# A change to a kernel

A Trainium2 kernel in raw Bass. Each change is traced through the code before it is run; then its result is given, and at the end why.

## The inputs

From the reference program:

~~~python
D_MODEL = 2048
BATCH = 1
SEQ = 128
DEPTH = 1
DEC_BATCH = 1
DEC_SEQ = 512
PAST_LEN = 128
GRID_W = 64
D_RNN = 1024
RNN_BLOCKS = 8
RNN_BS = D_RNN // RNN_BLOCKS
CONV_W = 4
CONV_LEFT = 2
LRU_C = 8.0
N_HEADS = 8
HD = 64
VD = 2 * HD
QK_W = N_HEADS * 2 * HD
ATT_W = N_HEADS * VD
Q_BLOCK = 128
ROPE_BASE = 10000.0
ROPE_AXIS_DIM = HD // 2
N_EXPERTS = 16
D_EXPERT = 1024
EC_FACTOR = 2
EPS = 1e-6
IN_COLS = 2 * D_RNN + 2 * QK_W + ATT_W + 2 * D_MODEL
SPLITS = (D_RNN, 2 * D_RNN, 2 * D_RNN + QK_W, 2 * D_RNN + 2 * QK_W, 2 * D_RNN + 2 * QK_W + ATT_W)
kernel_name = 'hybrid_diffusion_rglru_diffattn_ec'
~~~

The reference program's inputs, by name, type and shape:

~~~text
x_prompt: float32 [1, 128, 2048]
x_sample: float32 [1, 512, 2048]
cache_k: float32 [1, 1, 128, 8, 128]
cache_v: float32 [1, 1, 128, 8, 128]
state_rnn: float32 [1, 1, 2, 1024]
c: float32 [1, 2048]
c_ctx: float32 [2048]
w_mod: float32 [1, 2048, 12288]
b_mod: float32 [1, 12288]
g_pre1: float32 [1, 2048]
g_post1: float32 [1, 2048]
g_pre2: float32 [1, 2048]
g_post2: float32 [1, 2048]
w_in: float32 [1, 2048, 9216]
conv_w: float32 [1, 4, 1024]
conv_b: float32 [1, 1024]
lru_wr: float32 [1, 2, 8, 128, 128]
lru_br: float32 [1, 2, 1024]
lru_wi: float32 [1, 2, 8, 128, 128]
lru_bi: float32 [1, 2, 1024]
lru_lam: float32 [1, 2, 1024]
lam_q1: float32 [1, 64]
lam_k1: float32 [1, 64]
lam_q2: float32 [1, 64]
lam_k2: float32 [1, 64]
g_sub: float32 [1, 128]
w_a_out: float32 [1, 1024, 2048]
w_b_out: float32 [1, 1024, 2048]
w_o: float32 [1, 2048, 2048]
w_router: float32 [1, 2048, 16]
w_e_gate: float32 [1, 16, 2048, 1024]
w_e_up: float32 [1, 16, 2048, 1024]
w_e_down: float32 [1, 16, 1024, 2048]
~~~

## The kernel

This version passes the check below. Parts that the changes do not touch are left out, as marked.

~~~python
from contextlib import ExitStack
import numpy as np
import concourse.bass as bass
from concourse import mybir
F32 = mybir.dt.float32
F32R = mybir.dt.float32r
U32 = mybir.dt.uint32
ALU = mybir.AluOpType
ACT = mybir.ActivationFunctionType
AX = mybir.AxisListType
P = 128
D = 2048
N_LAT, N_CTX = 512, 128
N_TOK = N_LAT + N_CTX
TT = N_TOK // P
HALF = N_TOK // 2
KT = D // P
# ... lines 18 to 22 left out
NE = 16
D_EXP = 1024
CAP_LAT, CAP_CTX = 2 * N_LAT // NE, 2 * N_CTX // NE
CAP = CAP_LAT + CAP_CTX
# ... lines 27 to 34 left out
NEH = 3
NSLOT = 8
UNITS = 24
# ... lines 38 to 75 left out
def trunk(nc, a, out_ctx, out_lat, out_k, out_v, out_state):
    ctx = ExitStack()
    with ctx:
        base = -(-nc.sbuf_base // 64) * 64
        top = {"at": base}
        def at(name, shape, dt, offset):
            size = int(np.prod(shape[1:])) * 4
            assert offset % 32 == 0 and offset + size <= nc.sbuf_usable_end, (name, offset, size)
            return nc.alloc_sbuf_tensor_at(name, shape, dt, offset=offset)
# ... lines 85 to 92 left out
        UB = D * 4
# ... lines 94 to 98 left out
        ra, rb = area(KT * N_TOK * 4), area(KT * N_TOK * 4)
        hi = at("hi", [P, KT, N_TOK], F32R, ra)
        lo = at("lo", [P, KT, N_TOK], F32R, rb)
        ident = at("ident", [P, P], F32, area(P * 4))
# ... lines 103 to 105 left out
        misc = at("misc", [P, 32], F32, area(128))
        stats = at("stats", [P, 64], F32, area(256))
        state_col = at("state_col", [P, 2 * NB], F32, area(64))
        eps_col, lam_col, gsub_col, ones_col = (misc[:, i:i + 1] for i in range(4))
# ... lines 110 to 120 left out
        zT = at("zT", [P, KT, N_TOK], F32, rb)
        x_in = at("x_in", [P, TT, D], F32, ra)
        xT = at("xT", [P, KT, N_TOK], F32, rb)
# ... lines 124 to 185 left out
        lg = misc[:, 8:24]
# ... lines 187 to 189 left out
        late = s0 + TT * UB + 6016
        VL = at("vec_rows2", [P, 2, D], F32, late)
# ... lines 192 to 194 left out
        loA = at("loA", [P, KT, NA], F32R, rb)
        loB = at("loB", [P, KT, NB_], F32R, rb + KT * NA * 4)
        x_t = at("x_t", [P, 2, D], F32, ra + KT * NB_ * 4)
        shift = at("shift", [P, D], F32, ra + KT * NB_ * 4 + 2 * UB)
        x2T = [at("x2T_a", [P, KT, P], F32, rb), at("x2T_b", [P, KT, P], F32, ra + KT * NB_ * 4 + UB)]
        x2T_pair = at("x2T_pair", [P, KT, 2 * P], F32, ra)
        logit_rows = at("logit_rows", [P, 2 * P], F32, rb)
        lg2 = at("lg2", [P, 2, NE], F32, rb + 1024)
        aff2 = at("aff2", [P, 2, NE], F32, rb + 1024 + 128)
        h2 = at("h2", [P, 2, D], F32, rb + UB)
        junk_a = at("junk_a", [P, 512], F32, s0)
        part_rows = at("part_rows", [P, P], F32, rb)
        junk_b = at("junk_b", [P, 512], F32, rb + 2048)
# ... lines 208 to 211 left out
        T = place(s0 + TT * D * 4, [("aff", [P, 16], F32), ("affT", [NE, N_TOK], F32), ("vals", [NE, CAP], F32),
                                    ("idx", [NE, CAP], U32), ("idx_f", [NE, CAP], F32), ("wr", [P, KT, NE], F32),
# ... lines 214 to 216 left out
                                    ("val_e", [P, 1], F32), ("idx_e", [P, 1], U32)])
        vals_a = at("vals_a", [NE, CAP_LAT], F32, PLACED["wr"])
        idx_a = at("idx_a", [NE, CAP_LAT], U32, PLACED["wr"] + 256)
        idxf_a = at("idxf_a", [NE, CAP_LAT], F32, PLACED["wr"] + 512)
        pick = at("pick", [NE, CAP_LAT], F32, PLACED["wr"] + 768)
# ... lines 222 to 227 left out
        eb = split_at + 2 * NEH * UB
        E = place(eb, [("xs", [P, D], F32), ("ye", [P, D], F32), ("hid", [P, D_EXP], F32)])
        xs_hi = at("xs_hi", [P, KT, P], F32R, eb + 20480)
        xs_lo = at("xs_lo", [P, KT, P], F32R, eb + 20480 + KT * P * 4)
        hid_hi = at("hid_hi", [P, 8, P], F32R, eb + 20480 + 2 * KT * P * 4)
        hid_lo = at("hid_lo", [P, 8, P], F32R, late + UB + 192)
        raw2_at = rb + 2 * UB
        assert eb + 20480 + 2 * KT * P * 4 + 8 * P * 4 <= raw2_at and (late + UB + 192 - eb) % (P * 4) == 0
        raw2 = at("raw2", [P, 3, D], F32, raw2_at)
        assert raw2_at + 3 * UB <= rb + KT * N_TOK * 4
        raw3 = at("raw3", [P, D], F32, late)
        junk2 = at("junk2", [P, D], F32, rb)
        gained = at("gained", [P, TT, D], F32, split_at)
        y_split = at("y_split", [P, D], F32R, eb)
        ramp = at("ramp", [P, N_LAT], F32, PLACED["wr"])
        assert PLACED["swr"] == PLACED["wr"] + 1024 and PLACED["sm"] >= PLACED["wr"] + 2048
# ... lines 244 to 251 stand in the diff
        ps = ctx.enter_context(nc.psum_tensor("ps", [P, 8, 512], F32))
        d_mod = dram("d_mod", [2, 6 * D])
        d_proj = dram("d_proj", [72 * P, N_TOK])
        d_v = dram("d_v", [N_TOK, D_RNN])
        d_z = dram("d_z", [KT * P, N_TOK])
        d_vec = dram("d_vec", [6, D])
        d_h2 = dram("d_h2", [N_TOK, D])
# ... lines 259 to 263 left out
        halves_used = sem("halves_used")
# ... lines 265 to 267 left out
        S = {n: sem(n) for n in (
# ... lines 269 to 288 left out
            "idx_ready", "gathered", "xsT_done", "xs_hi_done", "xs_lo_done", "silu_done", "up_half", "hid_done", "hidT_done",
            "hidT_hi", "hidT_lo", "val_set", "ye_ready", "scattered", "g2_loaded",
            "y_out", "passed", "v_free", "turns0_loaded",
            "stage_free", "g_stage_free", "k_new_free", "o_n_free", "ye_free")}
        LATER = {"state_turned": ("rows_turned", 2), "state_row": ("cols_ready", 1), "state_stored": ("c_loaded", 48),
                 "rrows_turned": ("rows3_turned", 8), "bias_in": ("lam_val", 1), "bias_out": ("lam_spread", 1),
                 "swr_ready": ("a1_ready", 4), "o_squared": ("o_sq", NH), "rcols_ready": ("prm_set", NH),
                 "rs1_sum": ("small_dve", 2 + 2 * NH), "rs1_sqrt": ("small_act", 2), "f_sqrt": ("sqrt_x", TT),
                 "y_done": ("x2_ready", TT + 2), "pdT_hi": ("tok_hi", KT), "v_hi": ("mod_summed", 4), "v_lo": ("tok_lo", KT),
                 "qk_hi": ("xt_act", 2 * TT), "qk_lo": ("xt_dve", 2 * TT),
                 "part_taken": ("xt_act", 2 * TT + 2 * NH), "logit_summed": ("xt_dve", 2 * TT + 2 * NH),
                 "pad_set": ("prm_set", NH + 1),
# ... lines 301 to 307 stand in the diff
        CREDIT = {"mod_used": KT, "m_row_ready": 1, "bank_taken": TT, "v_free": 1, "in_taken": 2, "stage_free": 2,
                  "gate_taken": 2, "g_stage_free": 2, "k_new_free": 1, "o_ready": 1, "o_n_free": 1, "pdT_taken": 1,
                  "mix_done": 2, "ye_ready": 4, "ye_free": 1}
        def give(eng, *names):
            for n in names:
                eng.sem_inc(S[n], CREDIT[n])
        def wait(eng, name, value):
            eng.wait_ge(S[name], value + (LATER[name][1] if name in LATER else CREDIT.get(name, 0)))
        def used(n):
            return 2 * n + 2 * NHL
        def half_of(p):
            return slice(p * 1024, (p + 1) * 1024)
        def gate_slot(j):
            return j % 2
        def split_hi(act, quad, j, fine=False, slot=None):
# ... lines 323 to 326 left out
            for p in range(2 if fine else 1):
                act.wait_ge(halves_used, 2 * u + (p + 1 if fine else 2))
                s = half_of(p) if fine else slice(0, D)
                act.activation(w_hi[:, j % NHL, s], raw[:, slot, s], ACT.Copy).then_inc(hi_ready, 1 if fine else 2)
        def split_lo(dve, quad, j, fine=False, slot=None):
# ... lines 332 to 334 left out
            for p in range(2 if fine else 1):
                dve.wait_ge(hi_ready, 2 * u + (p + 1 if fine else 2))
                s = half_of(p) if fine else slice(0, D)
# ... lines 338 to 342 left out
        def f_slot(t):
            return raw_slot(F_UNIT + t)
        def f_loaded(t):
            j = (F_UNIT + t) % NSLOT
            return raw_loaded[j], (Q_EXP * INC if j < NRAW else 0) + (UNITS // NSLOT * NE + 1) * 16
        def unit_left(eng, k):
            eng.wait_ge(lo_ready, 2 * NRAW + 2 * (exp_unit(LAST, k) + 1))
# ... lines 350 to 352 left out
        def exp_loads(e, k):
            return (Q_EXP * INC if k % NSLOT < NRAW else 0) + (UNITS // NSLOT * e + k // NSLOT + 1) * 16
        def by_block(x):
            return x.rearrange("p (k n) -> p k n", n=CAP)
        def exp_unit(e, k):
            return Q_EXP * NRAW + e * UNITS + k
        def exp_split_hi(act, e, k):
            first = isinstance(e, int) and e == 0 and k < NEH
            act.wait_ge(raw_loaded[k % NSLOT], exp_loads(e, k))
            act.wait_ge(halves_used, used(Q_EXP * NRAW) if first else 2 * exp_unit(e, k))
            act.activation(we_hi[:, k % NEH, :], raw_slot(k), ACT.Copy).then_inc(hi_ready, 2)
        def exp_split_lo(dve, e, k):
            dve.wait_ge(hi_ready, 2 * exp_unit(e, k) + 2)
# ... lines 366 to 372 left out
        def v_split_hi(act, kq, fine):
            start_loaded(act, V_AT[kq])
            for p in range(2 if fine else 1):
                act.wait_ge(halves_used, 2 * (Q_V * NRAW + kq) + 2)
                s = half_of(p) if fine else slice(0, D)
                act.activation(w_hi[:, kq % NHL, s], raw[:, kq, s], ACT.Copy).then_inc(hi_ready, 1 if fine else 2)
# ... lines 379 to 382 left out
        def ab_banks(n, br):
            if n < 2:
                return ((slice(4, 6), slice(0, 2)), (slice(6, 8), slice(2, 4)))[n][br]
            return ((slice(4, 6), slice(6, 8)), (slice(0, 2), slice(2, 4)))[n % 2][br]
# ... lines 387 to 394 left out
        def o_bank_wait(eng, ps_, c, i):
# ... lines 396 to 398 left out
            else:
                eng.wait_ge(halves_used, used((Q_O + 4 * ps_ + c + 1) * 4))
# ... lines 401 to 404 left out
        def blocks(x):
            return x.rearrange("p (b n) -> p b n", b=4)
# ... lines 407 to 422 left out
        def _(sp):
# ... lines 424 to 498 left out
            sp.wait_ge(halves_used, used(Q_AB * 4))
            for i, ks in ((1, slice(6, NB)), (0, slice(NB, KT - 1))):
# ... lines 501 to 530 left out
            def expert(e):
                for k in range(UNITS):
                    u, first = exp_unit(e, k), isinstance(e, int) and k < NSLOT
# ... lines 534 to 537 left out
                    elif k == 4:
                        sp.wait_ge(halves_used, used(Q_EXP * 4))
# ... lines 540 to 554 left out
            for v in range(2):
                unit_left(sp, KT + v)
                sp.dma_start(G2[:, v, :], row(d_vec[4 + v:5 + v, :])).then_inc(S["g2_loaded"], 16)
            sp.wait_ge(S["scattered"], LAST * 16)
            for t in range(TT - 1):
                unit_left(sp, F_UNIT + t)
                sp.dma_start(f_slot(t), d_f[t * P:(t + 1) * P, :]).then_inc(f_loaded(t)[0], 16)
            wait(sp, "state_row", 1)
# ... lines 563 to 581 stand in the diff
            give(pool, "v_free", "stage_free", "g_stage_free", "k_new_free", "o_n_free", "ye_free")
            def plain():
                pool.sem_inc(S["passed"], 1)
            def stored(done, value, free):
                pool.wait_ge(S[done], value)
                pool.sem_inc(S[free], 1)
            def flat(x):
# ... lines 589 to 709 left out
            for i, (g, gain) in enumerate(((4, "g_pre2"), (2, "g_post1"), (5, "g_post2"))):
                for v in range(2):
                    sl = slice(32 * i + 16 * v, 32 * i + 16 * v + 16)
# ... lines 713 to 735 left out
            pool.wait_ge(halves_used, used((Q_O + 4) * 4))
# ... lines 737 to 768 left out
            def scatter(e):
                wait(pool, "ye_ready", 2 * e + 2)
                plain()
                pool.indirect_dma_start(d_f, bass.IndirectOffsetOnAxis(T["sidx"][0:CAP, 0:1], 0), E["ye"][0:CAP, :],
                                        None, compute_op=ALU.add).then_inc(S["scattered"], 16)
                stored("scattered", (e + 1) * 16, "ye_free")
            for x in (xs_hi, xs_lo, hid_hi, hid_lo):
                pool.memset(x[:, :, CAP:].bitcast(F32), 0.0).then_inc(S["pad_set"], 1)
# ... lines 777 to 780 left out
            wait(pool, "ye_ready", 2 * LAST + 2)
            plain()
            pool.indirect_dma_start(d_f, bass.IndirectOffsetOnAxis(T["sidx"][0:CAP_CTX, 0:1], 0), E["ye"][0:CAP_CTX, :],
                                    None, compute_op=ALU.add).then_inc(S["scattered"], 16)
        @block.scalar
        def _(act):
# ... lines 787 to 791 left out
            act.dma_start(ident[:], a["ident"]).then_inc(S["c_loaded"], 16)
# ... lines 793 to 813 left out
            def tokens(k):
# ... lines 815 to 818 left out
                act.activation(hi[:, k, :], xT[:, k, :], ACT.Copy).then_inc(S["tok_hi"], 1)
            def row_out(s):
# ... lines 821 to 823 left out
                act.activation(A["m_rows"][:, s % 2, :], ps[:, start_bank(s), :], ACT.Copy).then_inc(S["row_act"], 1)
# ... lines 825 to 850 left out
            act.activation(A["sp_b"][:], A["sp_a"][:], ACT.Exp, scale=-1.0).then_inc(S["small_act"], 1)
            for kq in range(4):
                split_hi(act, Q_V + 1, kq + 1)
            def gates_hi(n):
                wait(act, "xc_ready", n + 1)
                act.activation(xc_hi[:], C["xc"][:], ACT.Copy).then_inc(S["row_act"], 1)
                act.wait_ge(S["lruw_loaded"], n * 32 + 32)
                act.activation(lw_hi[:], C["lru_w"][:], ACT.Copy).then_inc(S["row_act"], 1)
            for u in range(32):
# ... lines 860 to 864 left out
                act.activation(stage[:, u % 2, 0:HALF], ps[:, 5, 0:HALF], ACT.Copy).then_inc(S["in_taken"], 1)
                act.wait_ge(halves_used, used(u + Q_IN * 4 + 1))
                act.activation(stage[:, u % 2, HALF:N_TOK], ps[:, 6, 0:HALF], ACT.Copy).then_inc(S["in_taken"], 1)
                if u % 8 == 6:
                    wait(act, "mod_used", (u // 8 + 1) * KT)
                    act.activation(acc_hi[:], mod_acc[:], ACT.Copy).then_inc(S["mod_hi"], 1)
            act.sem_inc(phase, 1)
            att = C["att"]
            def branch(k):
                brings = {0: (S["z_loaded0"], 16), 3: (S["z_loaded1"], 32), 6: (S["z_loaded1"], 48), NB: (S["z_loaded0"], 32)}
                if k == 0:
                    act.wait_ge(halves_used, used(Q_AB * 4))
# ... lines 877 to 880 left out
                act.activation(hi[:, k, :], z_tile(k), ACT.Copy).then_inc(S["split_in_hi"], 1)
            def ab_second_hi(p):
                act.wait_ge(raw_loaded[1], (Q_AB + 1) * INC)
                act.wait_ge(halves_used, used(Q_AB * 4))
                act.activation(w_hi[:, 1, half_of(p)], raw[:, 1, half_of(p)], ACT.Copy).then_inc(hi_ready, 1)
            def head(h, final):
                def take(j, half):
# ... lines 888 to 890 left out
                    else:
                        act.wait_ge(halves_used, used(h * 4 + Q_GATE * 4 + j + 1))
                    act.activation(C["g_stage"][:, j % 2, half * HALF:(half + 1) * HALF], ps[:, 5 + half, 0:HALF],
                                   ACT.Copy).then_inc(S["gate_taken"], 1)
# ... lines 895 to 906 left out
                def lru_root(d):
                    act.wait_ge(S["lru_q"], h * 2 + d + 1)
                    act.activation(L[f"lr{d}"][:], L[f"ld{d}"][:], ACT.Sqrt).then_inc(S["lru_sqrt"], 1)
                def exps(qt):
# ... lines 911 to 915 left out
                    for c in range(2):
# ... lines 917 to 921 left out
                        act.activation(dst, src, ACT.Exp, scale=ATT_SCALE, bias=att[:, i:i + 1],
                                       accum_out=att[:, 8 + i:9 + i]).then_inc(S["score_exp"], 1)
                def take_T(qt):
# ... lines 925 to 932 left out
                    else:
                        act.activation(pc_hi[:], ps[:, 4, 0:P], ACT.Copy).then_inc(S["pdT_hi"], 1)
# ... lines 935 to 941 left out
                act.activation(q_hi[:], C["q"][:], ACT.Copy).then_inc(S["qk_hi"], 1)
                act.wait_ge(S["kt_taken"], h * 2 + 2)
                act.activation(k_hi[:], C["k_all"][:], ACT.Copy).then_inc(S["qk_hi"], 1)
# ... lines 945 to 967 left out
                act.activation(v_hi[:], C["v"][:], ACT.Copy).then_inc(S["v_hi"], 1)
# ... lines 969 to 982 left out
                else:
                    ab_second_hi(0)
                    act.activation(misc[:, 4:5], eps_col, ACT.Sqrt)
                act.wait_ge(S["ms_done"], h + 1)
                for b, s in ((2, slice(0, N_LAT)), (3, slice(N_LAT, N_TOK))):
                    last = act.activation(rsd[:, s], ps[:, b, 0:s.stop - s.start], ACT.Sqrt, bias=eps_col)
# ... lines 989 to 1010 left out
            def mixed_hi(x, kq, cols):
                for k in range(4 * kq, 4 * kq + 4):
                    if x is hiA and (k == 0 or k >= KT - 2):
                        wait(act, "mix_done", max(k + 1, KT - 2))
                    act.activation(x[:, k, :], mix[:, k, cols], ACT.Copy).then_inc(S["split_in_hi"], 1)
            act.wait_ge(halves_used, used((Q_AB + 4) * 4))
            def squares(ps_, c):
                b, n = o_banks(ps_, c)
                for i in range(n):
# ... lines 1020 to 1025 left out
                    act.activation((junk_a, junk_b)[ps_][:], ps[:, b + i, :], ACT.Square,
                                   accum_out=stats[:, 16 + 4 * t + c:17 + 4 * t + c]).then_inc(S["o_squared"], 1)
            def first_root(ps_):
                wait(act, "rs1_sum", ps_ + 1)
                sl = (slice(42, 45), slice(40, 42))[ps_]
                act.activation(stats[:, sl], stats[:, sl], ACT.Sqrt, bias=eps_col, scale=1.0 / D
                               ).then_inc(S["rs1_sqrt"], 1)
            def square(q):
# ... lines 1034 to 1037 left out
                own.done(act.activation(h2[:, q % 2, :], t_out[:, t, :], ACT.Square, accum_out=stats[:, 48 + t:49 + t]))
                own.settle()
                act.activation(stats[:, 48 + t:49 + t], stats[:, 48 + t:49 + t], ACT.Sqrt, bias=eps_col, scale=1.0 / D
                               ).then_inc(S["x2_sqrt"], 1)
            def take_x2(q, banks, first=0):
                for g in range(first, 4):
                    ks = slice(4 * g, 4 * g + 4)
# ... lines 1045 to 1051 left out
                    act.activation(dst, ps[:, banks[g], :].rearrange("p (k n) -> p k n", k=4), ACT.Copy
                                   ).then_inc(S["x2T_taken"], 1)
            def exp_logits(q):
                act.wait_ge(S["logit_max"], q + 1)
                act.activation(T["aff"][:], lg, ACT.Exp, bias=T["sm"][:, 1:2],
                               accum_out=T["sm"][:, 2:3]).then_inc(S["logit_exp"], 1)
            for c in range(4):
                for kq in range(4):
                    if c == 0:
                        mixed_hi(hiA, kq, slice(NB_, N_TOK))
                    split_hi(act, Q_O + c, kq + 1)
                    if c == 0:
                        mixed_hi(hiB, kq, slice(0, NB_))
                squares(0, c)
            for c in range(4):
# ... lines 1067 to 1083 left out
                if c < 3:
                    act.wait_ge(S["logit_done"], c + 1)
                    act.activation(part_rows[:], ps[:, 6, 0:P], ACT.Copy).then_inc(S["part_taken"], 1)
                if 0 < c < 3:
                    exp_logits(c)
                if c == 3:
                    act.activation(misc[:, 4:5], eps_col, ACT.Sqrt)
# ... lines 1091 to 1097 left out
            act.activation(logit_rows[:], ps[:, 6, 0:2 * P], ACT.Copy).then_inc(S["x2T_taken"], 1)
            act.activation(misc[:, 5:6], eps_col, ACT.Exp)
            act.wait_ge(S["logit_max"], 4)
            for i in range(2):
                act.activation(aff2[:, i, :], lg2[:, i, :], ACT.Exp, bias=T["sm"][:, 2 + i:3 + i],
                               accum_out=T["sm"][:, 4 + i:5 + i]).then_inc(S["logit_exp"], 1)
            act.activation(misc[:, 4:5], eps_col, ACT.Silu)
            for k in range(NEH):
                exp_split_hi(act, 0, k)
            def take_xs(e, par):
                for g, ks in enumerate(XS_GROUPS):
# ... lines 1109 to 1127 stand in the diff
                    if k < UNITS:
                        exp_split_hi(act, e, k)
                    else:
                        exp_split_hi(act, e + 1, k - UNITS)
                    if k == 10:
                        act.wait_ge(halves_used, used(exp_unit(e, 8)))
                        act.activation(E["hid"][0:CAP, :].rearrange("p (b n) -> p b n", b=2), ps[0:CAP, a_:a_ + 2, :],
                                       ACT.Silu).then_inc(S["silu_done"], 1)
                    if k == 17:
                        for h in range(2):
                            act.wait_ge(S["hidT_done"], 2 * e + h + 1)
                            act.activation(hid_hi[:, 4 * h:4 * h + 4, 0:CAP], by_block(ps[:, (a_, b_)[h], 0:4 * CAP]), ACT.Copy).then_inc(S["hidT_hi"], 1)
                    if k == 19 and not last:
                        take_xs(e + 1, 1 - par)
                if last:
                    last_rows(e, a_)
                    return
                act.wait_ge(halves_used, used(exp_unit(e, UNITS)))
                act.wait_ge(S["val_set"], e + 1)
                act.activation(E["ye"][0:CAP, 0:1024].rearrange("p (b n) -> p b n", b=2), ps[0:CAP, a_:a_ + 2, :],
                               ACT.Identity, scale=T["val_e"][0:CAP, :]).then_inc(S["ye_ready"], 1)
            take_xs(0, 0)
            with act.Fori(0, NE // 2 - 1) as i:
                expert(2 * i, 0, False)
                expert(2 * i + 1, 1, False)
# ... lines 1153 to 1177 stand in the diff
            dve.sem_inc(lo_ready, 2 * NRAW + 2 * Q_V * NRAW)
            own = Own(dve, dve_own)
            TS, TTn, STT = dve.tensor_scalar, dve.tensor_tensor, dve.scalar_tensor_tensor
            dve.memset(eps_col, EPS)
            dve.memset(mean_mat[:], 1.0 / P)
            dve.memset(A["ones_row"][:], 1.0).then_inc(S["const_set"], 1)
            own.done(dve.memset(A["ones2"][:], 0.0))
# ... lines 1185 to 1191 left out
            dve.tensor_reduce(sel2[:], ident[:].rearrange("p (q r) -> p r q", q=4)[:, 0:2, :], AX.X, ALU.add)
# ... lines 1193 to 1195 left out
            def norm_diagonal(t):
                dve.wait_ge(S["sqrt_x"], t + 1)
                own.done(dve.reciprocal(stats[:, 16 + t:17 + t], stats[:, 8 + t:9 + t]))
                own.settle()
                TS(A["diag"][:, t % 2, :], ident[:], stats[:, 16 + t:17 + t], None, ALU.mult).then_inc(S["xn_ready"], 1)
# ... lines 1201 to 1205 left out
            def mod_columns(s):
# ... lines 1207 to 1212 left out
                last = TTn(dst, r, A["cols_b"][:, None, 16 + n:20 + n].to_broadcast([P, 2, 4]), ALU.add)
                if g:
                    own.done(last)
                    own.settle()
                    last = STT(A["A1"][:, :, 4 * h:4 * h + 4], dst, 1.0,
                               A["cols_b"][:, None, 4 * h:4 * h + 4].to_broadcast([P, 2, 4]), ALU.add, ALU.mult)
# ... lines 1219 to 1234 left out
            def take_values(c):
                wait(dve, "v_free", c)
                for t in range(TT):
                    if t < TT - 1:
                        dve.wait_ge(S["bank_done"], c * (TT - 1) + t + 1)
                    else:
                        dve.wait_ge(halves_used, used((Q_V + c + 1) * 4))
# ... lines 1242 to 1256 left out
            dve.tensor_reduce(A["lams"][0:1, 0:2], A["lamp"][:], AX.X, ALU.add).then_inc(S["small_dve"], 1)
# ... lines 1258 to 1260 left out
            TS(A["lams"][0:1, 5:6], A["lams"][0:1, 4:5], LAM_INIT, None, ALU.add).then_inc(S["lam_val"], 1)
            lam16, sa, sb_, sc_, sd = A["cols2"][:, 72:88], A["sp_a"][:], A["sp_b"][:], A["sp_c"][:], A["sp_d"][:]
            own.done(TS(sc_, lam16, -1.0, None, ALU.mult))
# ... lines 1264 to 1266 left out
            own.done(TS(sd, sb_, 2.0, None, ALU.add))
# ... lines 1268 to 1274 left out
            own.done(TS(sd, sa, 1.0 / 15, None, ALU.mult))
            own.settle()
            for n in (13, 11, 9, 7, 5, 3):
                own.done(STT(sd, sd, 1.0 / n, sa, ALU.add, ALU.mult))
                own.settle()
            own.done(STT(sd, sd, 1.0, sb_, ALU.add, ALU.mult))
            own.done(TS(sc_, sc_, 0.0, None, ALU.max))
            own.settle()
            own.done(STT(sd, sd, 2.0, sc_, ALU.mult, ALU.add))
# ... lines 1284 to 1287 left out
            own.done(TS(prm_all[:, :, LAM_:LAM_ + 2].rearrange("p b m -> p m b"), sdv, 8.0, None, ALU.mult))
            own.done(TS(prm_all[:, :, NEG:NEG + 2].rearrange("p b m -> p m b"), sdv, -8.0, None, ALU.mult))
            own.done(TS(gsub_col, A["cols2"][:, 104:105], 1.0 - LAM_INIT, None, ALU.mult))
# ... lines 1291 to 1296 left out
            def mod_tile(g, k):
# ... lines 1298 to 1302 left out
                for v in range(2):
                    w, c = mod_raw[:, slot, :], A["sc"][:, v * KT + k:v * KT + k + 1]
                    if k == 0:
                        last = TS(mod_acc[:, v, :], w, c, None, ALU.mult)
# ... lines 1307 to 1322 left out
            def mod_row2(g):
# ... lines 1324 to 1326 left out
                TTn(m, ps[0:2, 0:4, :], m, ALU.add).then_inc(S["m_row_ready"], 1)
# ... lines 1328 to 1385 left out
            def head(h, final):
                split_lo(dve, Q_GATE + h, 1)
                dve.wait_ge(S["rope_loaded"], 16)
                def rotate(i, x, turned, loaded, dst):
# ... lines 1390 to 1396 left out
                    TTn(dst[:, 0:N_LAT], x[:, 0:N_LAT], turned[:], ALU.add).then_inc(S["qk_ready"], 1)
# ... lines 1398 to 1403 left out
                def lru_square(d):
# ... lines 1405 to 1408 left out
                    STT(ld, ld, 1.0, lr, ALU.add, ALU.mult).then_inc(S["lru_q"], 1)
# ... lines 1410 to 1444 left out
                def row_max(qt):
# ... lines 1446 to 1451 left out
                    TS(att[:, i:i + 2], att[:, 16:18], -ATT_SCALE, None, ALU.mult).then_inc(S["score_max"], 1)
# ... lines 1453 to 1528 left out
            def mixed(n, j, a_banks, b_banks, first=()):
# ... lines 1530 to 1534 left out
                dve.wait_ge(halves_used, used(n + Q_AB * 4 + 1))
# ... lines 1536 to 1539 left out
                TTn(m, m, G["mix_b"][:], ALU.add).then_inc(S["mix_done"], 1)
# ... lines 1541 to 1554 left out
            def evict(ps_, c):
                b, n = o_banks(ps_, c)
                for i in range(n):
                    t = (2 + i, i)[ps_]
                    wait(dve, "o_squared", o_index(ps_, c, i))
                    cs = slice(c * 512, (c + 1) * 512)
                    TTn(t_out[:, t, cs], ps[:, b + i, :], VL[:, int(t == TT - 1), cs], ALU.mult).then_inc(S["o_taken"], 1)
# ... lines 1562 to 1580 left out
            def first_norm(ps_):
                ts = ((2, 5), (0, 2))[ps_]
                sl = slice(40 + ts[0], 40 + ts[1])
                dve.tensor_reduce(stats[:, sl], stats[:, 16 + 4 * ts[0]:16 + 4 * ts[1]].rearrange("p (t c) -> p t c", c=4),
                                  AX.X, ALU.add).then_inc(S["rs1_sum"], 1)
# ... lines 1586 to 1608 left out
            def second_shift(q):
                own.settle()
                h = even_odd(h2[:, q % 2, :])
                TTn(h, h, by_parity(shift[:]), ALU.add).then_inc(S["h2_ready"], 1)
            def logits(q):
# ... lines 1614 to 1623 left out
                TS(sm[:, 1:2], sm[:, 0:1], -1.0, None, ALU.mult).then_inc(S["logit_max"], 1)
            def affinities(q):
# ... lines 1626 to 1628 left out
                TS(aff[:], aff[:], sm[:, 3:4], None, ALU.mult).then_inc(S["aff_ready"], 1)
# ... lines 1630 to 1633 left out
            def last_affinities():
# ... lines 1635 to 1641 left out
                TS(sm[:, 2:4], sm[:, 0:2], -1.0, None, ALU.mult).then_inc(S["logit_max"], 1)
# ... lines 1643 to 1648 left out
                for i in range(2):
                    last = TS(aff2[:, i, :], aff2[:, i, :], sm[:, 6 + i:7 + i], None, ALU.mult)
# ... lines 1651 to 1671 left out
            def best_context():
                best(N_LAT, N_TOK, T["vals"][:, CAP_LAT:], T["idx"][:, CAP_LAT:], range(2), 1, 1)
                own.done(dve.tensor_copy(T["idx_f"][:, CAP_LAT:], T["idx"][:, CAP_LAT:]))
                own.settle()
                own.done(TS(T["idx_f"][:, CAP_LAT:], T["idx_f"][:, CAP_LAT:], float(N_LAT), None, ALU.add))
            def merge_best():
                v, f = T["vals"][:, 0:CAP_LAT], T["idx_f"][:, 0:CAP_LAT]
                own.settle()
                own.done(TTn(pick[:], v, vals_a[:, ::-1], ALU.is_ge))
                own.done(dve.tensor_copy(f, T["idx"][:, 0:CAP_LAT]))
# ... lines 1682 to 1687 left out
                TTn(f, f, idxf_a[:, ::-1], ALU.add).then_inc(S["top_ready"], 1)
# ... lines 1689 to 1757 left out
            own.done(dve.tensor_copy(T["val_t"][0:CAP, 0:NE], ps[0:CAP, 6, 0:NE]))
            own.done(dve.tensor_copy(T["idx_t"][0:CAP, 0:NE], ps[0:CAP, 7, 0:NE]))
            own.settle()
            dve.tensor_copy(T["idx_e"][0:CAP, :], T["idx_t"][0:CAP, 0:1]).then_inc(S["idx_ready"], 1)
            def take_xs(e, par):
                for g, ks in enumerate(XS_GROUPS):
                    dve.wait_ge(S["xs_hi_done"], 3 * e + g + 1)
                    TTn(xs_lo[:, ks, 0:CAP], by_block(ps[:, 4 * par + 1 + g, 0:(ks.stop - ks.start) * CAP]),
                        xs_hi[:, ks, 0:CAP].bitcast(F32), ALU.subtract
                        ).then_inc(S["xs_lo_done"], 1)
            def select_rows(step):
# ... lines 1769 to 1771 left out
                elif step == 1:
                    own.settle()
                    ones = one.to_broadcast([P, N_LAT])
                    own.done(dve.tensor_tensor_scan(ramp[:], ones, ones, -1.0, ALU.mult, ALU.add))
                elif step == 2:
                    own.done(dve.tensor_copy(ident_r[:], ident[:]))
                    for r in range(2):
                        own.done(dve.tensor_copy(mine[CAP_LAT * r:CAP_LAT * (r + 1), :], T["idx_t"][0:CAP_LAT, LAST:NE]))
# ... lines 1780 to 1785 stand in the diff
                    if k == NEH and not last:
                        dve.wait_ge(S["xsT_done"], 3 * e + 3)
                    if k == 12:
                        wait(dve, "ye_free", e)
                    if k == 17:
                        dve.wait_ge(S["silu_done"], e + 1)
                        for h in range(2):
                            if h == 0:
                                dve.wait_ge(S["up_half"], e + 1)
                            else:
                                dve.wait_ge(halves_used, used(exp_unit(e, KT)))
                            hid = E["hid"][0:CAP, h * 512:(h + 1) * 512]
                            TTn(hid, hid, ps[0:CAP, a_ + 2 + h, :], ALU.mult).then_inc(S["hid_done"], 1)
                        for h in range(2):
                            dve.wait_ge(S["hidT_hi"], 2 * e + h + 1)
                            TTn(hid_lo[:, 4 * h:4 * h + 4, 0:CAP], by_block(ps[:, (a_, b_)[h], 0:4 * CAP]),
                                hid_hi[:, 4 * h:4 * h + 4, 0:CAP].bitcast(F32), ALU.subtract
                                ).then_inc(S["hidT_lo"], 1)
                    if k < UNITS:
                        exp_split_lo(dve, e, k)
                    else:
                        exp_split_lo(dve, e + 1, k - UNITS)
                    if k == NEH and not last:
                        dve.tensor_copy(T["idx_e"][0:CAP, :], T["idx_t"][0:CAP, bass.ds(e + 1, 1)]
# ... lines 1810 to 1815 left out
                    if k == 12 and last:
                        dve.tensor_copy(T["sidx"][0:CAP_CTX, :], T["idx_t"][CAP_LAT:CAP, e:e + 1])
                    elif k == 12:
                        dve.tensor_copy(T["sidx"][0:CAP, :], T["idx_t"][0:CAP, bass.ds(e, 1)])
                    if k == 12:
                        dve.tensor_copy(T["val_e"][0:CAP, :], T["val_t"][0:CAP, bass.ds(e, 1)]
                                        ).then_inc(S["val_set"], 1)
                    if k == 19 and not last:
# ... lines 1824 to 1836 stand in the diff
                TS(E["ye"][0:CAP, 1024:].rearrange("p (b n) -> p b n", b=2), ps[0:CAP, a_ + 2:a_ + 4, :],
                   T["val_e"][0:CAP, :], None, ALU.mult).then_inc(S["ye_ready"], 1)
            for k in range(NEH):
                exp_split_lo(dve, 0, k)
            take_xs(0, 0)
            with dve.Fori(0, NE // 2 - 1) as i:
                expert(2 * i, 0, False)
                expert(2 * i + 1, 1, False)
            expert(NE - 2, 0, False)
# ... lines 1846 to 1857 stand in the diff
                    last = TTn(blocks(gained[:, t, :]), ps[:, 4 * (t % 2):4 * (t % 2) + 4, :], blocks(G2[:, 0, :]), ALU.mult)
                else:
                    dve.wait_ge(*f_loaded(t))
                    last = TTn(gained[:, t, :], f_slot(t), G2[:, 1, :], ALU.mult)
                last.then_inc(S["f_gained"], 1)
                wait(dve, "f_gained", i + 1)
            def result(i, t):
                wait(dve, "f_sqrt", i + 1)
                own.done(dve.reciprocal(stats[:, 16 + t:17 + t], stats[:, 8 + t:9 + t]))
                own.settle()
                if t == 2:
                    TS(spread[:], ident[:], stats[:, 16 + t:17 + t], None, ALU.mult).then_inc(S["spread_set"], 1)
                    return
                for p in range(2 if i == TT - 1 else 1):
                    s = half_of(p) if i == TT - 1 else slice(0, D)
                    STT(gained[:, t, s], gained[:, t, s], stats[:, 16 + t:17 + t], t_out[:, t, s], ALU.mult, ALU.add
# ... lines 1874 to 1878 left out
        def _(pe):
            pe.sem_inc(halves_used, 2 * NHL + 2 * Q_V * NRAW)
            def turn(out, in_, n=P):
                return pe.transpose(out, in_, ident[0:n, 0:n])
# ... lines 1883 to 1935 left out
            def wide(quad, c, first_bank_free, out_sem, tok_wait):
                for kq in range(4):
                    unit_wait(pe, quad, kq)
                    for kk in range(4):
                        k = 4 * kq + kk
                        tok_wait(k)
                        s = slice(kk * 512, (kk + 1) * 512)
                        for t in range(TT):
                            if k == 0:
                                first_bank_free(t)
                            ts = slice(t * P, (t + 1) * P)
# ... lines 1947 to 1950 left out
                    last.then_inc(halves_used, 2)
            def first_values(k, amid=None):
                kq, s = k // 4, slice(k % 4 * 512, k % 4 * 512 + 512)
# ... lines 1954 to 1956 left out
                for t in range(TT):
                    ts = slice(t * P, (t + 1) * P)
# ... lines 1959 to 1964 left out
                if k % 4 == 3:
                    last.then_inc(halves_used, 2)
# ... lines 1967 to 2021 left out
            with pe.Fori(0, 4) as g:
                for n in range(8):
                    unit_wait(pe, Q_IN + g * 2 + n // 4, n % 4)
                    for half in range(2):
                        wait(pe, "in_taken", (g * 8 + n) * 2 + half - 1)
                        last = unit_piece(n % 4, half, range(KT), 5 + half)
                        last.then_inc(*((S["in_a_done"], 1) if half == 0 else (halves_used, 2)))
# ... lines 2029 to 2036 left out
            def head(h, steps):
# ... lines 2038 to 2097 left out
                for piece in range(32):
# ... lines 2099 to 2104 left out
                    if part == 3:
                        last.then_inc(*((S["gate_a_done"], 1) if half == 0 else (halves_used, 2)))
# ... lines 2107 to 2113 left out
            def ab_part(j, br, banks, first=False):
# ... lines 2115 to 2127 left out
                last.then_inc(*((S["ab_a"], 1) if br == 0 else (halves_used, 2)))
# ... lines 2129 to 2155 left out
            def o_unit(ps_, c, kq, amid=None):
# ... lines 2157 to 2159 left out
                for kk in range(4):
# ... lines 2161 to 2177 left out
                    if kk == 3:
                        last.then_inc(halves_used, 2)
# ... lines 2180 to 2271 left out
            turn(ps[0:CAP, 6, 0:NE], T["vals"][:], NE)
            turn(ps[0:CAP, 7, 0:NE], T["idx_f"][:], NE).then_inc(S["topT_done"], 1)
            def turn_xs(b, blocks, done):
                for k in blocks:
                    n = k % 6 if k < 12 else k - 12
                    at_ = k % 2 * (D // 2) + k // 2 * P
                    last = turn(ps[:, b + 1 + k // 6, n * CAP:(n + 1) * CAP], E["xs"][0:CAP, at_:at_ + P], CAP)
                if done:
                    last.then_inc(S["xsT_done"], 1)
            def expert_half(e, k, p, out, b, s_hi, s_lo, start, stop, first_bank=None):
                pe.wait_ge(lo_ready, 2 * NRAW + 2 * exp_unit(e, k) + p + 1)
                for n in range(2):
                    s = slice(p * 1024 + n * 512, p * 1024 + (n + 1) * 512)
# ... lines 2285 to 2287 left out
                last.then_inc(halves_used, 1)
            def expert(e, par, last_one):
                a_, b_ = 4 * par, 4 - 4 * par
                out = ps
                wait(pe, "ye_ready", 2 * e - 2)
                for k in range(KT):
                    for p in range(2):
# ... lines 2295 to 2297 left out
                        expert_half(e, k, p, out, a_ + 2 * (k // 8), xs_hi[:, kt, :], xs_lo[:, kt, :], kt == 0, kt == KT - 1,
# ... lines 2299 to 2302 left out
                for h in range(2):
                    pe.wait_ge(S["hid_done"], 2 * e + h + 1)
                    for k in range(4):
                        last = turn(ps[:, (a_, b_)[h], k * CAP:(k + 1) * CAP],
                                    E["hid"][0:CAP, (4 * h + k) * P:(4 * h + k + 1) * P], CAP)
                    last.then_inc(S["hidT_done"], 1)
                    if h == 0 and last_one:
                        wait(pe, "ye_ready", 2 * e)
# ... lines 2311 to 2317 left out
                for k in range(8):
                    if k in (0, 4):
                        pe.wait_ge(S["hidT_lo"], 2 * e + k // 4 + 1)
                    for p in range(2):
                        expert_half(e, KT + k, p, out, a_ + 2 * p, hid_hi[:, k, :], hid_lo[:, k, :], k == 0, k == 7)
# ... lines 2323 to 2331 left out
            for t in range(TT - 1):
                b = 4 * (t % 2)
                if t:
                    pe.wait_ge(*f_loaded(t))
                else:
                    wait(pe, "f0_lo", 1)
                    wait(pe, "state_row", 1)
                if t == 1:
                    wait(pe, "y_lo", 4)
# ... lines 2341 to 2366 stand in the diff
        "w_e_down"]
_OUTS = [(1, N_CTX, D), (1, N_LAT, D), (1, 1, N_CTX, NH, 2 * HD), (1, 1, N_CTX, NH, 2 * HD), (1, 1, 2, D_RNN)]
def kernel(**inputs):
    import concourse.bacc as bacc
    from concourse.bass_utils import run_bass_kernel_spmd
    nc = bacc.Bacc("TRN2", target_bir_lowering=False, num_devices=1)
    given = {n: np.ascontiguousarray(inputs[n]) for n in _INS}
    given["rope"] = rope_tables()
    given["ident"] = np.eye(P, dtype=np.float32)
# ... lines 2376 to 2383 left out
~~~

## The check

Each version is built for the chip and then run in the instruction-level simulator with its race detector on. The run must end, and the outputs must be finite and agree with the reference within bounds. A version can fail by a data race, a semaphore race, a deadlock, NaN or inf, wrong values, a read of memory that it has not written, or a refusal by the build. The simulator fills memory that was never written with NaN and refuses most reads of bytes that still belong to an earlier tile. The race detector takes semaphore waits and drains, with what follows from them, as order. Queue order serves between TensorE's matmuls and transposes, except in the row-tile case below; on another engine it does not order a compute instruction's write after an earlier compute instruction's read, whatever the distance. It also counts as data races, when nothing orders them, two engines on one PSUM bank and 32-partition quadrant, reads included; two matmuls from different row tiles of one tiling mode into one bank and quadrant; and two Pool instructions in which different Q7 cores both read or both write the same 16 partitions, the cores being counted from each operand's start partition. A wait on an engine's compute instruction covers its earlier compute instructions. Most reads of SBUF or PSUM bytes last written under another tensor's name are refused, padding included.

## Change 1, to the kernel above

~~~diff
--- before.py
+++ after.py
@@ -244,8 +244,8 @@
         sel_tok = at("sel_tok", [P, N_LAT], F32R, late + UB + 192 + 8 * P * 4)
         ident_r = at("ident_r", [P, P], F32R, late + UB + 192 + 8 * P * 4 + N_LAT * 4)
         spread = at("spread", [P, P], F32, late + UB + 192 + 9 * P * 4 + N_LAT * 4)
-        f_hi = at("f_hi", [P, D], F32R, late)
-        f_lo = at("f_lo", [P, D], F32R, raw2_at)
+        f_hi = at("f_hi", [P, D], F32R, eb + 20480)
+        f_lo = at("f_lo", [P, D], F32R, eb + 20480 + KT * P * 4)
         G2 = at("G2", [P, 2, D], F32, raw_at)
         assert PLACED["idx_e"] + 64 <= late, PLACED["idx_e"] - s0 - TT * UB
         state_rows = at("state_rows", [2 * NB, P], F32, PLACED["affT"])
@@ -301,7 +301,7 @@
                  "y_hi": ("silu_done", NE), "y_lo": ("hidT_lo", 2 * NE), "f_summed": ("hidT_done", 2 * NE),
                  "f_gained": ("val_set", NE), "f_half": ("up_half", NE),
                  "f0_hi": ("hidT_hi", 2 * NE), "f0_lo": ("hid_done", 2 * NE), "y2_done": ("silu_done", NE + 4),
-                 "spread_set": ("hid_done", 2 * NE + 1), "y2_summed": ("hidT_done", 2 * NE + TT - 1),
+                 "spread_set": ("hid_done", 2 * NE + 1), "y2_summed": ("hidT_done", 2 * NE + 2 * (TT - 1)),
                  "gates_hi": ("row_act", 8), "gates_lo": ("small_dve", 2)}
         for name, (early, _) in LATER.items():
             S[name] = S[early]
@@ -563,19 +563,19 @@
             sp.dma_start(out_state[0, 0].rearrange("d (b p) -> (d b) p", p=P), state_rows[:]
                          ).then_inc(S["state_stored"], 16)
             unit_left(sp, F_UNIT + TT - 1)
-            wait(sp, "f_summed", 1)
             sp.wait_ge(S["scattered"], NE * 16)
             sp.dma_start(f_slot(TT - 1), d_f[N_LAT:N_TOK, :]).then_inc(f_loaded(TT - 1)[0], 16)
             for i, t in enumerate((0, 1, TT - 1)):
                 wait(sp, "y_done", i + 1)
                 dst = out_lat[0, t * P:(t + 1) * P, :] if t < TT - 1 else out_ctx[0]
                 sp.dma_start(dst, gained[:, t, :]).then_inc(S["y_out"], 16)
-            wait(sp, "y2_done", 1)
-            sp.dma_start(out_lat[0, 2 * P:3 * P, :], f_slot(2)).then_inc(S["y_out"], 16)
+            for p in range(2):
+                wait(sp, "y2_done", p + 1)
+                sp.dma_start(out_lat[0, 2 * P:3 * P, half_of(p)], f_slot(2)[:, half_of(p)]).then_inc(S["y_out"], 16)
             for p in range(2):
                 wait(sp, "y_done", 4 + p)
                 sp.dma_start(out_lat[0, 3 * P:, half_of(p)], gained[:, 3, half_of(p)]).then_inc(S["y_out"], 16)
-            sp.wait_ge(S["y_out"], (TT + 1) * 16)
+            sp.wait_ge(S["y_out"], (TT + 2) * 16)
             wait(sp, "state_stored", 16)
         @block.gpsimd
         def _(pool):
@@ -1109,19 +1109,15 @@
                     act.wait_ge(S["xsT_done"], 3 * e + g + 1)
                     act.activation(xs_hi[:, ks, 0:CAP], by_block(ps[:, 4 * par + 1 + g, 0:(ks.stop - ks.start) * CAP]), ACT.Copy).then_inc(S["xs_hi_done"], 1)
             def last_rows(e, a_):
-                act.activation(misc[:, 4:5], eps_col, ACT.Sqrt)
-                unit_left(act, UNITS - 2)
                 act.wait_ge(*f_loaded(0))
                 act.activation(f_hi[:], f_slot(0), ACT.Copy).then_inc(S["f0_hi"], 1)
+                act.activation(misc[:, 4:5], eps_col, ACT.Sqrt)
                 act.wait_ge(S["val_set"], e + 1)
                 for p in range(2):
                     act.wait_ge(halves_used, used(exp_unit(e, UNITS)) - 1 + p)
                     for c in (2 * p, 2 * p + 1):
                         act.activation(y_split[0:CAP_LAT, c * 512:(c + 1) * 512], ps[0:CAP_LAT, a_ + c, :], ACT.Identity,
                                        scale=T["val_e"][0:CAP_LAT, :]).then_inc(S["y_hi"], 1)
-                    act.activation(E["ye"][0:CAP_CTX, half_of(p)].rearrange("p (b n) -> p b n", b=2),
-                                   ps[CAP_LAT:CAP, a_ + 2 * p:a_ + 2 * p + 2, :], ACT.Identity,
-                                   scale=T["val_e"][CAP_LAT:CAP, :]).then_inc(S["ye_ready"], 1)
             def expert(e, par, last):
                 a_, b_ = 4 * par, 4 - 4 * par
                 for k in range(NEH, UNITS + (0 if last else NEH)):
@@ -1153,25 +1149,27 @@
             expert(NE - 2, 0, False)
             expert(NE - 1, 1, True)
             for i, t in enumerate(TAIL):
-                if t < TT - 1:
-                    wait(act, "f_summed", t + 1)
-                    f = ps[:, 4 * (t % 2):4 * (t % 2) + 4, :]
-                else:
-                    act.wait_ge(*f_loaded(t))
-                    f = blocks(f_slot(t))
-                if i:
+                f = blocks(f_slot(t)) if t == TT - 1 else ps[:, 4 * (t % 2):4 * (t % 2) + 4, :]
+                if i >= 2:
+                    if t == TT - 1:
+                        act.wait_ge(*f_loaded(t))
+                    else:
+                        wait(act, "f_summed", 2 * t + 2)
                     own.settle()
                     own.done(act.activation(blocks(junk2[:]), f, ACT.Square, accum_out=stats[:, t:t + 1]))
                     own.settle()
                 else:
                     for p in range(2):
+                        wait(act, "f_summed", 2 * t + p + 1)
                         act.activation(junk2[:, half_of(p)].rearrange("p (b n) -> p b n", b=2), f[:, 2 * p:2 * p + 2, :],
-                                       ACT.Square, accum_out=stats[:, 5 * p:5 * p + 1]).then_inc(S["f_half"], 1)
-                    wait(act, "f_half", 3)
+                                       ACT.Square, accum_out=stats[:, t + 5 * p:t + 5 * p + 1]).then_inc(S["f_half"], 1)
+                    wait(act, "f_half", 3 * i + 3)
                 act.activation(stats[:, 8 + t:9 + t], stats[:, t:t + 1], ACT.Sqrt, bias=eps_col, scale=1.0 / D
                                ).then_inc(S["f_sqrt"], 1)
-            wait(act, "y2_summed", 1)
-            act.activation(blocks(f_slot(2)), ps[:, 0:4, :], ACT.Copy).then_inc(S["y2_done"], 1)
+            for p in range(2):
+                wait(act, "y2_summed", p + 1)
+                act.activation(f_slot(2)[:, half_of(p)].rearrange("p (b n) -> p b n", b=2), ps[:, 2 * p:2 * p + 2, :],
+                               ACT.Copy).then_inc(S["y2_done"], 1)
         @block.vector
         def _(dve):
             give(dve, "m_row_ready", "pdT_taken", "bank_taken", "o_ready", "mix_done", "ye_ready")
@@ -1780,6 +1778,11 @@
                 else:
                     own.settle()
                     TS(sel_tok[:], ramp[:], mine, None, ALU.is_equal)
+            def last_ctx(p, e, a_):
+                dve.wait_ge(halves_used, used(exp_unit(e, UNITS)) - 1 + p)
+                TS(E["ye"][0:CAP_CTX, half_of(p)].rearrange("p (b n) -> p b n", b=2),
+                   ps[CAP_LAT:CAP, a_ + 2 * p:a_ + 2 * p + 2, :], T["val_e"][CAP_LAT:CAP, :], None, ALU.mult
+                   ).then_inc(S["ye_ready"], 1)
             def expert(e, par, last):
                 a_, b_ = 4 * par, 4 - 4 * par
                 for k in range(NEH, UNITS + (0 if last else NEH)):
@@ -1824,13 +1827,15 @@
                         take_xs(e + 1, 1 - par)
                 if last:
                     wait(dve, "f0_hi", 1)
-                    unit_left(dve, UNITS - 1)
                     TTn(f_lo[:], f_slot(0), f_hi[:].bitcast(F32), ALU.subtract).then_inc(S["f0_lo"], 1)
+                    dve.wait_ge(S["val_set"], e + 1)
+                    last_ctx(0, e, a_)
                     for c in range(4):
                         wait(dve, "y_hi", c + 1)
                         cs = slice(c * 512, (c + 1) * 512)
                         STT(y_split[CAP_LAT:2 * CAP_LAT, cs], ps[0:CAP_LAT, a_ + c, :], T["val_e"][0:CAP_LAT, :],
                             y_split[0:CAP_LAT, cs].bitcast(F32), ALU.mult, ALU.subtract).then_inc(S["y_lo"], 1)
+                    last_ctx(1, e, a_)
                     return
                 dve.wait_ge(S["val_set"], e + 1)
                 dve.wait_ge(halves_used, used(exp_unit(e, UNITS)))
@@ -1846,12 +1851,13 @@
             expert(NE - 1, 1, True)
             dve.wait_ge(S["g2_loaded"], 32)
             def gain(i, t):
-                if i == 0:
+                if i < 2:
                     for p in range(2):
-                        wait(dve, "f_half", p + 1)
+                        wait(dve, "f_half", 3 * i + p + 1)
                         if p:
-                            TTn(stats[:, 0:1], stats[:, 0:1], stats[:, 5:6], ALU.add).then_inc(S["f_half"], 1)
-                        last = TTn(gained[:, t, half_of(p)].rearrange("p (b n) -> p b n", b=2), ps[:, 2 * p:2 * p + 2, :],
+                            TTn(stats[:, t:t + 1], stats[:, t:t + 1], stats[:, 5 + t:6 + t], ALU.add).then_inc(S["f_half"], 1)
+                        last = TTn(gained[:, t, half_of(p)].rearrange("p (b n) -> p b n", b=2),
+                                   ps[:, 4 * t + 2 * p:4 * t + 2 * p + 2, :],
                                    G2[:, 0, half_of(p)].rearrange("p (b n) -> p b n", b=2), ALU.mult)
                 elif t < TT - 1:
                     wait(dve, "f_sqrt", i + 1)
@@ -2341,26 +2347,28 @@
                     wait(pe, "ye_ready", 2 * NE)
                 if t >= 2:
                     wait(pe, "f_gained", t - 1)
-                for c in range(4):
-                    cs = slice(c * 512, (c + 1) * 512)
-                    if t:
-                        pe.matmul(ps[:, b + c, :], ident[:], f_slot(t)[:, cs], start=True, stop=False)
-                    else:
-                        pe.matmul(ps[:, b + c, :], ident_r[:], f_hi[:, cs], start=True, stop=False)
-                        pe.matmul(ps[:, b + c, :], ident_r[:], f_lo[:, cs], start=False, stop=False)
-                for c in range(4):
-                    if t == 0:
-                        wait(pe, "y_lo", c + 1)
-                    last = pe.matmul(ps[:, b + c, :], sel_tok[:, t * P:(t + 1) * P], y_split[:, c * 512:(c + 1) * 512],
-                                     start=False, stop=True)
-                last.then_inc(S["f_summed"], 1)
+                for p in range(2):
+                    for c in (2 * p, 2 * p + 1):
+                        cs = slice(c * 512, (c + 1) * 512)
+                        if t:
+                            pe.matmul(ps[:, b + c, :], ident[:], f_slot(t)[:, cs], start=True, stop=False)
+                        else:
+                            pe.matmul(ps[:, b + c, :], ident_r[:], f_hi[:, cs], start=True, stop=False)
+                            pe.matmul(ps[:, b + c, :], ident_r[:], f_lo[:, cs], start=False, stop=False)
+                    for c in (2 * p, 2 * p + 1):
+                        if t == 0:
+                            wait(pe, "y_lo", c + 1)
+                        last = pe.matmul(ps[:, b + c, :], sel_tok[:, t * P:(t + 1) * P], y_split[:, c * 512:(c + 1) * 512],
+                                         start=False, stop=True)
+                    last.then_inc(S["f_summed"], 1)
             wait(pe, "f_gained", 3)
             for c in range(4):
                 pe.matmul(ps[:, c, :], ident[:], t_out[:, 2, c * 512:(c + 1) * 512], start=True, stop=False)
             wait(pe, "spread_set", 1)
             for c in range(4):
                 last = pe.matmul(ps[:, c, :], spread[:], gained[:, 2, c * 512:(c + 1) * 512], start=False, stop=True)
-            last.then_inc(S["y2_summed"], 1)
+                if c % 2:
+                    last.then_inc(S["y2_summed"], 1)
 _INS = ["x_prompt", "x_sample", "cache_k", "cache_v", "state_rnn", "c", "c_ctx", "w_mod", "b_mod", "g_pre1", "g_post1",
         "g_pre2", "g_post2", "w_in", "conv_w", "conv_b", "lru_wr", "lru_br", "lru_wi", "lru_bi", "lru_lam", "lam_q1",
         "lam_k1", "lam_q2", "lam_k2", "g_sub", "w_a_out", "w_b_out", "w_o", "w_router", "w_e_gate", "w_e_up",
~~~

### Trace

1. The hunks, in order.
- `f_hi` moves from `late` to `eb + 20480`. `f_lo` moves from `raw2_at` to `eb + 20480 + KT * P * 4`.
- `y2_summed` base becomes 2·NE + 8.
- SP drops its `f_summed` wait before loading `f_slot(4)`, stores row block 2 in halves, and waits for `y_out` (TT+2)·16.
- ACT `last_rows` drops `unit_left` and the context rows.
- ACT tail: halves for i = 0 and 1, on `f_summed`, `f_half`, `junk2`, `stats`. `y2_done` is given twice.
- DVE gains `last_ctx`, which writes `ye` and gives `ye_ready`, and drops `unit_left`.
- DVE `gain` uses halves for i < 2.
- PE sums per half and gives `f_summed` twice per t. `y2_summed` is given twice.

2. New homes. `f_hi` is 2048·4 = 8192 bytes, and `xs_hi` is 16·128·4 = 8192 bytes, so `f_hi` covers `xs_hi` exactly, `f_lo` covers `xs_lo`, and `hid_hi` starts where `f_lo` ends. Can ACT write `f_hi` while PE still reads `xs_hi`? At k = 17 ACT waited for `hidT_done` 2e+h+1, which PE gives after every `expert_half` with k < KT. DVE waited for `used(exp_unit(e, KT))` and then `f0_hi`. The old owners are finished.

3. Removed waits. The `unit_left` calls guarded raw slots that `f_hi` and `f_lo` no longer occupy. The source `f_slot(0)` is guarded by `act.wait_ge(*f_loaded(0))`, and DVE follows through `f0_hi`. SP still has `unit_left(sp, F_UNIT + TT - 1)` and `scattered` NE·16 before loading block 4. `raw_slot` is left out, but no new reader at `late` is printed. This closes.

4. `last_ctx`. With CAP_LAT = 64 and CAP = 80, DVE reads PSUM partitions 64..79 of banks 4,5 and then 6,7, while ACT reads partitions 0..63 of those banks. The Trainium skill's PSUM page says different quadrants of one bank do not collide. PE is writing banks 6,7 while banks 4,5 are read; `used(...) - 1 + p` gates each half. `ye` is free because DVE took `wait(dve, "ye_free", e)` at k = 12. `ye_ready` still gets two increments in the last expert, so Pool's 2·LAST+2 and PE's 2·NE need both. The operands are one PSUM tensor and one SBUF `[P,1]` scalar, which DVE accepts. `val_set` is waited first. Closed.

5. Counts. `f_summed` runs 1,2 (t=0), 3,4 (t=1), 5,6, 7,8. ACT waits for 2t+p+1 or 2t+2, and `y2_summed` begins at +8: matched. `f_half` runs 1,2 from ACT and 3 from DVE, then 4,5 and 6. ACT waits for 3 and then 6, and DVE for 1,2 and 4,5: no early fill. `stats` columns are 0,5 and 1,6, so the sums do not collide. `y_out` is 3+2+2 = 7 = TT+2. `y2_done` counts 1,2 after `y_hi`'s four.

6. PSUM in the tail. ACT squares banks b,b+1 after `f_summed` while PE writes b+2,b+3. DVE reads a half only after ACT's `f_half` for it. The t=1 gain uses `4 * t + 2 * p`, banks 4..7. PE's t=2 waits for `f_gained` 1 and t=3 for `f_gained` 2. No bank conflict appears.

7. SBUF in the tail. ACT now writes `junk2[:, half_of(0)]` after `f_summed` 1 rather than after the whole of t=0. `junk2` is at `rb`. Does it touch the new `f_hi` or `f_lo`? The offset of `eb` against `rb` is needed, and the line that sets `split_at` is left out.

8. Placement from printed lines.
- `rb = ra + 40960`, because `area(KT * N_TOK * 4)` is 16·640·4.
- `eb = split_at + 2·3·8192 = split_at + 49152`.
- The printed assert requires `eb + 20480 + 16384 + 4096 <= rb + 16384`, so `eb <= rb - 24576`.
- NHL can be recovered. `split_hi` for unit u waits for 2u+2, while `ab_second_hi` for unit Q_AB·4+1 waits for `used(Q_AB*4)` = 2·Q_AB·4 + 2·NHL. Equating with 2(Q_AB·4+1)+2 gives NHL = 2.
- The hi and lo rings are then 2·2·8192 = 32768 bytes. The expert rings need 49152 from the same start, so they run 16384 into what follows. That cannot be `raw`, whose slots 0..3 stream expert weights at the same time.
- With the split area directly before `ra`, `split_at = ra - 32768` and `eb = ra + 16384 = rb - 24576`. The assert is then met with equality, and the raw2 assert also meets its end exactly (16384 + 24576 = 40960).

The adjacency is inferred, but these sums fit it exactly.

9. Bytes under that placement.
- `f_hi`: `rb - 4096` to `rb + 4096`.
- `f_lo`: `rb + 4096` to `rb + 12288`.
- `junk2`: `rb` to `rb + 8192`.

So `junk2` columns 0..1023 are the bytes of `f_hi` columns 1024..2047, and `junk2` columns 1024..2047 are `f_lo` columns 0..1023. The old `f_hi` and `f_lo`, at `late` and `raw2_at = rb + 16384`, were clear of it.

10. First trip, t=0. PE at p=0 sums c=0,1, reading `f_hi` and `f_lo` columns 0..1023, and gives `f_summed` 1. PE at p=1 then runs `pe.matmul(ps[:, b + c, :], ident_r[:], f_hi[:, cs], ...)` for c=2,3, reading columns 1024..2047. ACT at i=0, p=0 passes `wait(act, "f_summed", 2 * t + p + 1)` with value 1 and writes `junk2[:, 0:1024]` on those bytes. Does another wait order ACT behind the c=2,3 reads? The next ACT wait, `f_summed` 2, stands after the write. `y_lo` and `f_half` do not carry PE's p=1 progress to ACT. PE issues those matmuls soon after the increment, but issue order on PE orders nothing for ACT. The read and the write are unordered.

11. Other `junk2` trips. Half 1 waits for `f_summed` 2, after all reads of `f_hi` and `f_lo`. At i=1 `f_summed` 3 is later still, and ACT's own rewrite of `junk2` is covered by `f_half` 3. These close.

12. The remaining hunks hold: `y2_summed` per pair of banks lets ACT copy banks 0,1 while PE writes 2,3, and each SP half store waits for its own `y2_done`. The expected failure is ACT's first `junk2` half against PE's second-half read of `f_hi`, unordered on every schedule. The only doubt is the inferred adjacency of the split area and `ra`. The forecast is a data race in SBUF.

Verdict before the run: it fails with a data race (chance of passing: 10 in 100).

### Result

The version read memory that it had not written, or went out of bounds.

~~~text
RuntimeError: Attempt to read data for sbuf tensor f_hi_209 (id: 166) accessed memory that's potentially conflicting with
  - junk2_202 (line 84, 
~~~

## Trying a fix

Steps 9 and 10 found it. The message's reader `f_hi_209` is PE's second-half operand, and `junk2_202` is ACT's first scratch half; line 84 is the allocation in `at`, where the text is cut. Starting `junk2` at `f_hi`'s base makes equal halves coincide.

~~~diff
--- before.py
+++ after.py
@@ -237,5 +237,5 @@
         assert raw2_at + 3 * UB <= rb + KT * N_TOK * 4
         raw3 = at("raw3", [P, D], F32, late)
-        junk2 = at("junk2", [P, D], F32, rb)
+        junk2 = at("junk2", [P, D], F32, eb + 20480)
         gained = at("gained", [P, TT, D], F32, split_at)
         y_split = at("y_split", [P, D], F32R, eb)
~~~

With one base, `f_summed` 1 follows all reads of `f_hi` columns 0..1023 and `f_summed` 2 those of the rest; PE's `f0_lo` wait covers DVE's read of `f_hi`. `junk2` no longer touches `f_lo`, and no count or wait changes. The 8192 bytes were already used by `f_hi`, so no space is added. What remains is a left-out user of `junk2` or a second fault in the rest of the change that this stop hid. Chance of passing: 86 in 100.

The patched version passed the check.

The pass confirms that ACT's halved squares and PE's halved sums can stay when `junk2` shares `f_hi`'s base; no overlap or line of the change is given up. The patch cures the fault, though the buffers still share bytes and rely on `f_summed` half by half. "PE's second-half operand" is inferred: the message names no engine, instruction or half. The patched version was not run on a chip, and no hunk was tested alone.

## Why change 1 failed

The deciding rule is the check's own: most reads of bytes last written under another tensor's name are refused.

The passing kernel was protected by `f_hi` at `late`, `f_lo` at `raw2_at`, and one `f_summed` after all four banks.

On a chip, not run, nothing orders the write and the read in the version with the change, and the Trainium skill's architecture overview calls unsynced access to the same memory a real hazard: PE could sum squares as `f_hi`.

The trace in hindsight. Steps 8 to 10 found the right bytes and the right pair. Step 12 went wrong: "The forecast is a data race in SBUF." It assumed that an unordered read and write must be reported as a race. Step 10 stopped at "The read and the write are unordered" and never asked what happens if the write lands first.

The two sides carry different names, and once ACT passes `f_summed` 1 its next instruction is the scratch write, while PE has four more matmuls on `f_hi` and `f_lo` after giving that increment. A write ahead of PE's second-half reads was plausible, which was enough to consider a refused read beside a race report. Which of c = 2 or 3 tripped is not shown.

The inferred adjacency in step 8 is consistent with the message. The pass of the patched version, which differs only in the base of `junk2`, showed no second fault.

To carry over. When a scratch buffer shares bytes with a differently named operand and a wait on it is split into halves, check that the first half's wait covers every read of the bytes that the first half writes; if the scratch write can land before such a read, this check may refuse the read under the old name rather than report a race.
